# Transformer stack with differential attention, mLSTM, gated delta rule and sparse attention

A Trainium2 kernel in raw Bass, and a series of changes to it. Each change is traced through the code, then its result is given.

The kernel keeps the residual stream in `H` and a normalised copy in `U`, both as eight chunks of 128 rows by 256 tokens, and runs each layer's feed-forward, attention, mLSTM, delta-rule and sparse-attention parts over reused units of `arena`. Python generators append instructions to one `Queue` per engine, and `together` interleaves two generators at their `yield` points. Every counted instruction raises its engine's semaphore by one and returns a token, and `emit` places a `wait_ge` for each semaphore among the tokens an instruction names, unless its engine has already waited for that value. Weights arrive by DMA in a ring of three `slots`, matmul results go to eight PSUM banks split over the rings `L`, `S` and `X`, and `Ring.take` hands out the readers that the next writer must wait for. Reuse of whole regions is ordered by `now()`, which names the latest count of the PE, DVE, ACT and Pool queues.

## The inputs

The reference program's inputs, by name, type and shape:

~~~text
x: float32 [1, 256, 1024]
c: float32 [1, 1024]
w_ada: float32 [1, 1024, 9216]
b_ada: float32 [1, 9216]
g_ff1: float32 [1, 1024]
w1_gate: float32 [1, 1024, 2816]
w1_up: float32 [1, 1024, 2816]
w1_down: float32 [1, 2816, 1024]
g_mix: float32 [1, 1024]
w_in: float32 [1, 1024, 7168]
lambda_q1: float32 [1, 64]
lambda_k1: float32 [1, 64]
lambda_q2: float32 [1, 64]
lambda_k2: float32 [1, 64]
g_subln: float32 [1, 128]
conv_w: float32 [1, 4, 1024]
conv_b: float32 [1, 1024]
w_mq: float32 [1, 4, 256, 256]
w_mk: float32 [1, 4, 256, 256]
w_mv: float32 [1, 4, 256, 256]
w_if: float32 [1, 3, 4, 256, 8]
b_if: float32 [1, 8]
ml_skip: float32 [1, 1024]
g_mlnorm: float32 [1, 1024]
w_proj_a: float32 [1, 1024, 1024]
w_proj_b: float32 [1, 1024, 1024]
w_out: float32 [1, 1024, 1024]
g_ff2: float32 [1, 1024]
w2_gate: float32 [1, 1024, 2816]
w2_up: float32 [1, 1024, 2816]
w2_down: float32 [1, 2816, 1024]
g_final: float32 [1024]
c_2: float32 [1, 1024]
rel_bias_2: float32 [32, 16]
ada_w_2: float32 [2, 1024, 3072]
ada_b_2: float32 [2, 3072]
norm_g_2: float32 [2, 1024]
a_in_w_2: float32 [1, 1024, 4112]
a_conv_w_2: float32 [1, 4, 3072]
a_A_log_2: float32 [1, 8]
a_dt_bias_2: float32 [1, 8]
a_onorm_g_2: float32 [1, 128]
a_out_w_2: float32 [1, 1024, 1024]
kv_norm_g_2: float32 [1024]
kv_w_2: float32 [1024, 768]
cmp_pos_k_2: float32 [32, 64]
cmp_pos_v_2: float32 [32, 64]
cmp_k_w1_2: float32 [2048, 256]
cmp_k_w2_2: float32 [256, 64]
cmp_v_w1_2: float32 [2048, 256]
cmp_v_w2_2: float32 [256, 64]
b_in_w_2: float32 [1, 1024, 4144]
b_out_w_2: float32 [1, 1024, 1024]
final_g_2: float32 [1024]
~~~

## The kernel

This version passes the check below. Parts that the changes do not touch are left out, as marked.

~~~python
from contextlib import ExitStack
import numpy as np
import concourse.bass as bass
from concourse import mybir
P = 128
T = 256
D = 1024
DFF = 2816
F32 = mybir.dt.float32
ALU = mybir.AluOpType
ACT = mybir.ActivationFunctionType
AX = mybir.AxisListType
NEG = -1e30
EPS = 1e-6
UNIT = 2080
SLOT = 4096
NSLOT = 3
VEC = [("c", 8), ("b_ada", 72), ("g_ff1", 8), ("g_mix", 8), ("g_subln", 1), ("conv_w", 32), ("conv_b", 8),
       ("ml_skip", 8), ("g_mlnorm", 8), ("g_ff2", 8), ("g_final", 8), ("c_2", 8), ("ada_b_2", 48),
       ("norm_g_2", 16), ("a_conv_w_2", 96), ("a_onorm_g_2", 1), ("kv_norm_g_2", 8), ("final_g_2", 8),
       ("cmp_pos_k_2", 16), ("cmp_pos_v_2", 16), ("w_if", 192), ("cmp_k_w2_2", 128), ("cmp_v_w2_2", 128),
       ("b_i", 1), ("b_f", 1), ("a_dt_bias_2", 1), ("a_A_log_2", 1), ("lam", 256), ("rel_bias_2", 16)]
CST = [("ident", 128), ("ones", 128), ("mean", 128), ("rot", 128), ("cos", 256), ("sin", 256), ("mblk", 256),
# ... lines 24 to 30 left out
VO, VN = offsets(VEC)
CO, CN = offsets(CST)
# ... lines 33 to 117 left out
class Queue:
    def __init__(self, sem):
        self.sem, self.n, self.items = sem, 0, []
    def __call__(self, fn, *waits, count=True):
        if count:
            self.n += 1
        self.items.append((flat(waits), fn, (self.sem, 1) if count else None))
        return (self.sem, self.n)
    def dma(self, fn, sem, *waits):
        self.items.append((flat(waits), fn, (sem, 16)))
    def emit(self, eng):
        seen = {}
        for waits, fn, inc in self.items:
            need = {}
            for s, v in waits:
                if v > max(seen.get(id(s), 0), need.get(id(s), (s, 0))[1]):
                    need[id(s)] = (s, v)
            for k, (s, v) in need.items():
                eng.wait_ge(s, v)
                seen[k] = v
            ins = fn(eng) if fn is not None else None
            if inc is not None:
                ins.then_inc(*inc)
def flat(x):
    if x is None:
        return []
    if isinstance(x, list) or (isinstance(x, tuple) and not (len(x) == 2 and isinstance(x[1], int))):
        return [y for e in x for y in flat(e)]
    return [x]
class Ring:
    def __init__(self, bufs):
        self.bufs, self.i, self.readers = bufs, -1, [[] for _ in bufs]
    def take(self):
        self.i = (self.i + 1) % len(self.bufs)
        assert self.readers[self.i] is not None, "still in use"
        r, self.readers[self.i] = self.readers[self.i], None
        return self.bufs[self.i], r, self.i
    def give(self, i, *toks):
        self.readers[i] = flat(toks)
def together(*gens):
    gens = list(gens)
    while gens:
        for g in list(gens):
            try:
                next(g)
            except StopIteration:
                gens.remove(g)
def run(gen):
    for _ in gen:
        pass
def build(nc, a, out, scratch):
    ctx = ExitStack()
    with ctx:
        def sb(name, shape):
            return ctx.enter_context(nc.sbuf_tensor(name, shape, F32))
        def sem(name):
            return ctx.enter_context(nc.semaphore(name))
# ... lines 175 to 177 left out
        H = sb("H", [P, 8, T])
        U = sb("U", [P, 8, T])
# ... lines 180 to 187 left out
        banks = [ctx.enter_context(nc.psum_tensor(f"ps{i}", [P, 512], F32)) for i in range(8)]
        L = Ring([b[:, :] for b in banks[0:3]])
        S = Ring([b[:, :] for b in banks[3:5]])
        X = Ring([b[:, :] for b in banks[5:8]])
        TA = Ring([tmpA[:, i, :] for i in range(3)])
        TB = Ring([tmpB[:, i, :] for i in range(3)])
        TC = Ring([tmpC[:, i, :] for i in range(2)])
        def V(name, r=P):
            o, n = VO[name]
            return vec[0:r, o:o + n]
        def C(name, r=P):
            o, n = CO[name]
            return cst[0:r, o:o + n]
        def B(i, n=2048):
            return arena[:, i * UNIT:i * UNIT + n]
        def B3(i):
            return B(i).rearrange("p (c t) -> p c t", t=T)
        def now():
            return [(q.sem, q.n) for q in (pe, dve, act, pool)]
        dbg_n = [0]
        def dump(ap):
            name = f"dbg{dbg_n[0]}"
            dbg_n[0] += 1
            n = 1
            for x in ap.shape[1:]:
                n *= x
            t = nc.dram_tensor(name, tuple(ap.shape), F32, kind="ExternalOutput").ap()
            sd = sem("s_" + name)
            sp.dma(lambda e: e.dma_start(t, ap), sd, now())
            for q in (pe, dve, act, pool, sp):
                q.items.append(([(sd, 16)], None, None))
        ident = C("ident")
        lvl = C("lvl").rearrange("p (n i) -> p n i", n=7)
        selc = C("selc").rearrange("p (h m) -> p h m", h=8)
        selr = C("selr", 8).rearrange("p (h m) -> p h m", h=8)
        mtri = C("mtri")
        mblk = C("mblk")
        s_vec, s_cst = sem("s_vec"), sem("s_cst")
        s_x = sem("s_x")
        sp.dma(lambda e: e.dma_start(vec[:, :], a["vec"]), s_vec)
        sp.dma(lambda e: e.dma_start(cst[:, :], a["cst"]), s_cst)
        vec_in, cst_in = (s_vec, 16), (s_cst, 16)
        sp.dma(lambda e: e.dma_start(H[:, :, :], a["xT"].rearrange("(c p) t -> p c t", p=P)), s_x)
        x_in = (s_x, 16)
        s_slot = [sem(f"s_slot{i}") for i in range(NSLOT)]
        slot_n = [0] * NSLOT
        ring = Ring([slots[:, i, :] for i in range(NSLOT)])
# ... lines 235 to 245 left out
        def mm(out_, lhsT, rhs, *waits, start=True, stop=True, count=False):
            return pe(lambda e: e.matmul(out_, lhsT, rhs, start=start, stop=stop), *waits, count=count)
        def tr(out_, in_, n, *waits, count=False):
            return pe(lambda e: e.transpose(out_, in_, ident[0:n, 0:n]), *waits, count=count)
        def actv(out_, in_, f, *waits, **kw):
            return act(lambda e: e.activation(out_, in_, f, **kw), *waits)
        def tt(q, out_, i0, i1, op, *waits):
            return q(lambda e: e.tensor_tensor(out_, i0, i1, op), *waits)
        def ts(q, out_, i0, s1, s2, op0, op1, *waits):
            if op1 is None:
                return q(lambda e: e.tensor_scalar(out_, i0, s1, None, op0), *waits)
            return q(lambda e: e.tensor_scalar(out_, i0, s1, s2, op0, op1), *waits)
# ... lines 258 to 272 left out
        def ada(w, first, blocks, vec0, bias):
            for b0 in range(blocks[0], blocks[1], 4):
                (wv,), arrived, si = load((0, w[:, b0 * P:(b0 + 4) * P]))
                ps, rd, pi = L.take()
                for j in range(4):
                    done = group(ps[:, j:j + 1],
                                 [(wv[:, k, j * P:(j + 1) * P], cs[:, vec0 + k:vec0 + k + 1]) for k in range(8)],
                                 None, [rd, arrived, cs_rdy] if j == 0 else None, count=j == 3)
                ring.give(si, done)
                c0 = first + b0
                tok = tt(dve, mods[:, c0:c0 + 4], ps[:, 0:4], bias[:, b0:b0 + 4], ALU.add, done, vec_in)
                L.give(pi, tok)
                for j in range(4):
                    mod_rdy[c0 + j] = tok
                yield
        def normed(gcol, sc0, sh0, dst, src_rdy, dst_free, tag):
            A = sm[:, 32 + 8 * tag:40 + 8 * tag]
            if sc0 is not None:
                a_rdy = stt(A, mods[:, sc0:sc0 + 8], 1.0, gcol, ALU.add, ALU.mult, mod_rdy[sc0 + 7], now())
            for c2 in range(4):
                tb, rd, bi = TA.take()
                sq = actv(tb[:, :].rearrange("p (c t) -> p c t", t=T), H[:, 2 * c2:2 * c2 + 2, :], ACT.Square, rd,
                          src_rdy[2 * c2:2 * c2 + 2])
                if c2 == 0:
                    ps, rd, pi = X.take()
                for j in range(2):
                    last = mm(ps[:, 0:T], C("mean"), tb[:, j * T:(j + 1) * T], rd if c2 + j == 0 else None, sq, cst_in,
                              start=c2 + j == 0, stop=c2 == 3 and j == 1, count=j == 1)
                TA.give(bi, last)
            sq = actv(rstd[:, :], ps[:, 0:T], ACT.Sqrt, last, eps_rdy, now(), bias=eps)
            X.give(pi, sq)
            r = dve(lambda e: e.reciprocal(rstd[:, :], rstd[:, :]), sq)
            toks = []
            for c in range(8):
                tk = tt(dve, dst[:, c, :], H[:, c, :], rstd[:, :], ALU.mult, r, dst_free if c == 0 else None)
                if sc0 is not None:
                    tk = actv(dst[:, c, :], dst[:, c, :], ACT.Identity, tk, a_rdy, mod_rdy[sh0 + 7],
                              scale=A[:, c:c + 1], bias=mods[:, sh0 + c:sh0 + c + 1])
                toks.append(tk)
            return toks
# ... lines 313 to 325 left out
        def linear(w, c0, cols, rhs, rdy, epi, width=512):
            kc = w.shape[0] // P
            for b in range(0, cols, width):
                if kc * width <= SLOT:
                    (wv,), arrived, si = load((0, w[:, c0 + b:c0 + b + width]))
                    pieces = [(wv, arrived, si, 0, kc)]
                else:
                    hk = kc // 2
                    pieces = []
                    for n in range(2):
                        (wv,), arrived, si = load((0, w[n * hk * P:(n + 1) * hk * P, c0 + b:c0 + b + width]))
                        pieces.append((wv, arrived, si, n * hk, hk))
                for j2 in range(width // 256):
                    ps, rd, pi = L.take()
                    for j in range(2):
                        o = j2 * 256 + j * 128
                        prs, rr = [], []
                        for wv, arrived, si, k0, n in pieces:
                            for k in range(n):
                                prs.append((wv[:, k, o:o + P], rhs[:, k0 + k, :]))
                                rr.append([arrived, rdy[k0 + k]])
                        done = group(ps[:, j * T:(j + 1) * T], prs, rr, rd, count=j == 1)
                    if j2 == width // 256 - 1:
                        for p in pieces:
                            ring.give(p[2], done)
                    L.give(pi, epi((b + j2 * 256) // 256, ps, done))
                    yield
        def ffn(wg, wu, wd, u_rdy, gate0, h_rdy):
            free = now()
            actT = arena[:, 0:22 * T].rearrange("p (c t) -> p c t", t=T)
            rdy = []
            for b in range(11):
                (g_, u_), arrived, si = load((0, wg[:, b * 256:(b + 1) * 256]), (2048, wu[:, b * 256:(b + 1) * 256]))
                for j in range(2):
                    ps, rd, pi = L.take()
                    group(ps[:, 0:T], [(g_[:, k, j * P:(j + 1) * P], U[:, k, :]) for k in range(8)],
                          [[arrived, u_rdy[k]] for k in range(8)], rd)
                    done = group(ps[:, T:2 * T], [(u_[:, k, j * P:(j + 1) * P], U[:, k, :]) for k in range(8)],
                                 None, None, count=True)
                    tb, rd, bi = TB.take()
                    tk = actv(tb[:, 0:T], ps[:, 0:T], ACT.Tanh, done, rd, scale=0.5)
                    tk = stt(tb[:, T:512], tb[:, 0:T], 1.0, ps[:, 0:T], ALU.add, ALU.mult, tk)
                    tk = tt(dve, actT[:, 2 * b + j, :], tb[:, T:512], ps[:, T:512], ALU.mult, tk, free)
                    TB.give(bi, tk)
                    L.give(pi, tk)
                    rdy.append(tk)
                ring.give(si, done)
                yield
            gq = ts(dve, sm[:, 96:104], mods[:, gate0:gate0 + 8], 0.25, None, ALU.mult, None, mod_rdy[gate0 + 7], now())
            def epi(pair, ps, done):
                for j in range(2):
                    c = 2 * pair + j
                    h_rdy[c] = stt(H[:, c, :], ps[:, j * T:(j + 1) * T], sm[:, 96 + c:97 + c], H[:, c, :],
                                   ALU.mult, ALU.add, done, gq, h_rdy[c])
                return h_rdy[c]
            yield from linear(wd, 0, D, actT, rdy, epi, width=256)
        def rows_rsqrt(srcs, rowof, nrow, scale, e, post, dst8, sq_to=None):
            ps, rd, pi = X.take()
            for n, (s, tk) in enumerate(srcs):
# ... lines 385 to 388 left out
                TC.give(bi, last)
            tk = ts(dve, dst8, ps[0:8, 0:T], scale / post ** 2, e / post ** 2, ALU.mult, ALU.add, last, now())
            X.give(pi, tk)
            tk = actv(dst8, dst8, ACT.Sqrt, tk)
            return dve(lambda en: en.reciprocal(dst8, dst8), tk)
        run(ada(a["w_ada"], 0, (0, 16), 0, V("b_ada")))
        h_rdy = [x_in] * 8
        u_rdy = normed(V("g_ff1"), 8, 0, U, h_rdy, None, 0)
        together(ffn(a["w1_gate"], a["w1_up"], a["w1_down"], u_rdy, 16, h_rdy), ada(a["w_ada"], 0, (16, 40), 0, V("b_ada")))
        dump(mods[:, 0:40]); dump(H[:, :, :])
        u_rdy = normed(V("g_mix"), 32, 24, U, h_rdy, now(), 1)
        lv = V("lam", 1)
        l1 = tt(dve, tmpA[0:1, 0, 0:128], lv[:, 0:128], lv[:, 128:256], ALU.mult, now())
        l2 = dve(lambda e: e.tensor_reduce(sm[0:1, 106:108], tmpA[0:1, 0, 0:128].rearrange("p (a n) -> p a n", a=2), AX.X, ALU.add), l1)
        TA.give(0, l2)
        l2 = actv(sm[0:1, 106:108], sm[0:1, 106:108], ACT.Exp, l2)
        l2 = stt(sm[0:1, 108:109], sm[0:1, 106:107], -1.0, sm[0:1, 107:108], ALU.mult, ALU.add, l2)
        l2 = ts(dve, sm[0:1, 108:109], sm[0:1, 108:109], -(0.8 - 0.6), None, ALU.add, None, l2)
        ps, rd, pi = X.take()
        l2 = mm(ps[:, 0:1], C("ones", 1), sm[0:1, 108:109], rd, l2, count=True)
        lam_rdy = actv(sm[:, 109:110], ps[:, 0:1], ACT.Copy, l2)
        X.give(pi, lam_rdy)
        nlam = sm[:, 109:110]
        w_in = a["w_in"]
        QR, KR, YA = B3(0), B3(1), B3(3)
        VA = B(2).rearrange("p (i n) -> p i n", i=2)
# ... lines 415 to 451 left out
        EB = sb("EB", [P, 2, 2, 384])
        AB = sb("AB", [P, 2, 384])
        AT = sb("AT", [P, 2, 384])
# ... lines 455 to 459 left out
        TILES = [(0, 0, 128, 128), (1, 128, 384, 0)]
# ... lines 461 to 468 left out
        def diff_attention():
            ya_rdy = []
            for h in range(8):
                ev, erd, ei = eb.take()
                s_, srd, s_i = stR.take()
                mx = []
                for c in range(2):
                    ps, rd, pi = S.take()
                    q = QR[64 * c:64 * c + 64, h, :]
                    k = KR[64 * c:64 * c + 64, h, :]
                    mm(ps[:, 0:128], q[:, 0:128], k[:, 0:128], rd, qk_rdy[("q", h)], qk_rdy[("k", h)])
                    done = mm(ps[:, 128:384], q[:, 128:256], k[:, 0:256], count=True)
                    for i, a0, a1, m0 in TILES:
                        tk = dve(lambda e, ps=ps, a0=a0, a1=a1, m0=m0, c=c, i=i, ev=ev, s_=s_: e.tensor_tensor_reduce(
                            ev[:, c, a0:a1], ps[:, a0:a1], mblk[:, m0:256], 0.125, NEG, ALU.add, ALU.max,
                            s_[:, 2 * c + i:2 * c + i + 1]), done, erd, srd)
                    S.give(pi, tk)
                    mx.append(tk)
                nm = ts(dve, s_[:, 4:8], s_[:, 0:4], -1.0, None, ALU.mult, None, mx)
                yield
                for c in range(2):
                    for i, a0, a1, m0 in TILES:
                        n = 2 * c + i
                        ex = actv(ev[:, c, a0:a1], ev[:, c, a0:a1], ACT.Exp, nm, bias=s_[:, 4 + n:5 + n],
                                  accum_out=s_[:, 8 + n:9 + n])
                r = dve(lambda e, s_=s_: e.reciprocal(s_[:, 12:16], s_[:, 8:12]), ex)
                r = ts(dve, s_[:, 14:16], s_[:, 14:16], nlam, None, ALU.mult, None, r, lam_rdy)
                a_, ard, ai = ab.take()
                for i, a0, a1, m0 in TILES:
                    tk = ts(dve, a_[:, a0:a1], ev[:, 0, a0:a1], s_[:, 12 + i:13 + i], None, ALU.mult, None, r, ard)
                    tk = stt(a_[:, a0:a1], ev[:, 1, a0:a1], s_[:, 14 + i:15 + i], a_[:, a0:a1], ALU.mult, ALU.add, tk)
                eb.give(ei, tk)
                stR.give(s_i, tk)
                yield
                aT, tk, ti, trd = transposed3(a_, tk)
                ab.give(ai, trd)
                ps, rd, pi = S.take()
                mm(ps[:, 0:T], VA[:, 0, h * P:(h + 1) * P], aT[:, 0:T], rd, tk, va_rdy, start=True, stop=False)
                done = mm(ps[:, 128:T], VA[:, 1, h * P:(h + 1) * P], aT[:, 256:384], start=False, stop=True, count=True)
                at.give(ti, done)
                tk = actv(YA[:, h, :], ps[:, 0:T], ACT.Copy, done, free0)
                S.give(pi, tk)
                ya_rdy.append(tk)
                yield
            r8 = rows[0:8, 0, :]
            rk = rows_rsqrt([(YA[:, h, :], ya_rdy[h]) for h in range(8)], list(range(8)), 8, 1.0 / 128, EPS, 0.8, r8)
            yield
            for h in range(8):
                ps, rd, pi = X.take()
                done = mm(ps[:, 0:T], selr[:, h, :], r8, rd, rk, count=True)
                tk = stt(YA[:, h, :], YA[:, h, :], V("g_subln"), ps[:, 0:T], ALU.mult, ALU.mult, done)
                X.give(pi, tk)
                out_rdy["ya", h] = tk
                if h % 2:
                    yield
        rows = sb("rows", [16, 8, T])
        out_rdy = {}
        XM = arena[:, 4 * UNIT:5 * UNIT].rearrange("p (c t) -> p c t", t=260)
        XC, OP = B3(5), B3(6)
        hw = sb("hw", [P, 40 + 96])
        hw1 = ts(dve, hw[:, 0:40], vec[:, VO["conv_w"][0]:VO["conv_w"][0] + 40], 0.5, None, ALU.mult, None)
        hw2 = ts(dve, hw[:, 40:136], V("a_conv_w_2"), 0.5, None, ALU.mult, None)
        z1 = dve(lambda e: e.memset(XM[:, :, 0:3], 0.0), free0)
# ... lines 532 to 545 left out
        def xm_epi(pair, ps, done):
            tk = actv(XM[:, 2 * pair:2 * pair + 2, 3:259], ps.rearrange("p (c t) -> p c t", t=T), ACT.Copy, done, free0)
            for c in (2 * pair, 2 * pair + 1):
                xm_rdy[c] = tk
                xc_rdy[c] = conv_silu(XM[:, c, :], [tk, z1], lambda k, c=c: hw[:, 8 * k + c:8 * k + c + 1], XC[:, c, :],
                                      hw[:, 32 + c:33 + c], hw1)
            return tk
        def tanh_epi(dst, rdy):
            def epi(pair, ps, done):
                tk = actv(dst[:, 2 * pair:2 * pair + 2, :], ps.rearrange("p (c t) -> p c t", t=T), ACT.Tanh, done, scale=0.5)
                rdy[2 * pair] = rdy[2 * pair + 1] = tk
                return tk
            return epi
        def seq(*gens):
            for g in gens:
                yield from g
        together(diff_attention(), seq(linear(w_in, 3 * D, D, U, u_rdy, xm_epi),
                                       linear(w_in, 4 * D, D, U, u_rdy, tanh_epi(OP, op_rdy)),
                                       ada(a["w_ada"], 0, (40, 72), 0, V("b_ada"))))
        dump(YA)
        dump(XC)
        MQ, MK, MVT, HC = B3(0), B3(1), B3(2), B3(2)
        MV = B(7).rearrange("p (i n) -> p i n", i=2)
        GA, GB = B3(8), B3(9)
        ga_rdy, gb_rdy = [None] * 8, [None] * 8
        YB = HC
        wif = V("w_if").rearrange("p (t h c g) -> p t h c g", t=3, h=4, c=2)
        gcol = sb("gcol", [P, 2, 20])
        xmv = XM[:, :, 3:259]
        def mlstm():
            free = now()
            (wq, wk), arrived, si = load((0, a["w_mq"]), (2048, a["w_mk"]))
            (wv,), arrived2, si2 = load((0, a["w_mv"]))
            q_r, k_r, vt_r, v_r = {}, {}, {}, {}
            for h in range(4):
                for w, arr, src, rdy, dst, rr in ((wq, arrived, XC, xc_rdy, MQ, q_r), (wk, arrived, XC, xc_rdy, MK, k_r),
                                                  (wv, arrived2, xmv, xm_rdy, MVT, vt_r)):
                    ps, rd, pi = L.take()
                    for e2 in range(2):
                        done = group(ps[:, e2 * T:(e2 + 1) * T],
                                     [(w[:, 2 * h + k, e2 * P:(e2 + 1) * P], src[:, 2 * h + k, :]) for k in range(2)],
                                     [[arr, rdy[2 * h + k]] for k in range(2)], rd, count=e2 == 1)
                    tk = actv(dst[:, 2 * h:2 * h + 2, :], ps.rearrange("p (c t) -> p c t", t=T), ACT.Copy, done, free)
                    L.give(pi, tk)
                    rr[h] = tk
                ps, rd, pi = L.take()
                for i in range(2):
                    done = group(ps[:, i * T:(i + 1) * T],
                                 [(xmv[:, 2 * h + k, i * P:(i + 1) * P], wv[:, 2 * h + k, :]) for k in range(2)],
                                 [[arrived2, xm_rdy[2 * h + k]] for k in range(2)], rd, count=i == 1)
                tk = tt_copy(MV[:, :, h * T:(h + 1) * T], ps.rearrange("p (i n) -> p i n", i=2), done, free)
                L.give(pi, tk)
                v_r[h] = tk
            ring.give(si, done)
            ring.give(si2, done)
            gtok = gcol[:, :, 0:8]
            ps, rd, pi = X.take()
            for i in range(2):
                prs, rr = [], []
                for t3, (buf, r_) in enumerate(((MQ, q_r), (MK, k_r), (MVT, vt_r))):
                    for h in range(4):
                        for c2 in range(2):
                            prs.append((buf[:, 2 * h + c2, i * P:(i + 1) * P], wif[:, t3, h, c2, :]))
                            rr.append(r_[h])
                done = group(ps[:, 8 * i:8 * i + 8], prs, rr, rd, count=i == 1)
            tk = tt_copy(gtok, ps[:, 0:16].rearrange("p (i g) -> p i g", i=2), done, free)
            X.give(pi, tk)
            gates_done = done
# ... lines 614 to 618 left out
            R = rows
# ... lines 620 to 630 left out
            tk2 = actv(R[0:4, 5, :], R[0:4, 5, :], ACT.Exp, tk2)
            tk3 = ts(dve, R[0:4, 4, :], R[0:4, 2, :], -1.0, None, ALU.mult, None, tk)
            ps, rd, pi = X.take()
            for i in range(2):
# ... lines 635 to 639 left out
            for h in range(4):
                ps, rd, pi = X.take()
                bc = mm(ps, selr[0:4, h, :], R[0:4, 4:6, :], rd, tk2, tk3, count=True)
                w_, wrd, wi = TA.take()
                xs = tt(dve, w_[:, 0:T], ps[:, 0:T], mtri[:, 0:T], ALU.add, bc, wrd)
                xs = tt(dve, w_[:, T:384], ps[:, 128:T], mtri[:, 256:384], ALU.add)
                em, emrd, emi = TB.take()
                emr = actv(em[:, 0:T], ps[:, T:512], ACT.Copy, bc, xs, emrd)
                X.give(pi, xs, emr)
                actv(w_[:, 0:T], w_[:, 0:T], ACT.Exp, xs, gs, bias=gcol[:, 0, 8 + h:9 + h])
                wr = actv(w_[:, T:384], w_[:, T:384], ACT.Exp, bias=gcol[:, 1, 8 + h:9 + h])
                sp_, rd, si_ = S.take()
                group(sp_[:, 0:T], [(MK[:, 2 * h + c, 0:P], MQ[:, 2 * h + c, :]) for c in range(2)], [[q_r[h], k_r[h]]] * 2, rd)
                done = group(sp_[:, T:384], [(MK[:, 2 * h + c, P:T], MQ[:, 2 * h + c, P:T]) for c in range(2)], None, None, count=True)
# ... lines 654 to 682 left out
            for h in range(4):
                ps, rd, pi = X.take()
                done = mm(ps[:, 0:T], selr[:, h, :], r8, rd, rk, count=True)
                for e2 in range(2):
                    c = 2 * h + e2
                    tk = stt(HC[:, c, :], HC[:, c, :], sm[:, 112 + c:113 + c], ps[:, 0:T], ALU.mult, ALU.mult, done, hg)
                    tk2 = stt(HC[:, c, :], XC[:, c, :], sm[:, 120 + c:121 + c], HC[:, c, :], ALU.mult, ALU.add, tk, hg)
                    tk3 = stt(HC[:, c, :], OP[:, c, :], 1.0, HC[:, c, :], ALU.add, ALU.mult, tk2, op_rdy[c])
                    out_rdy["yb", c] = tk3
                X.give(pi, tk)
                yield
        def tt_copy(o, i, *waits):
            return dve(lambda e: e.tensor_copy(o, i), *waits)
        one_row = rows[0:8, 7, :]
        one_rdy = dve(lambda e: e.memset(one_row, 1.0))
        together(mlstm(), seq(linear(w_in, 5 * D, D, U, u_rdy, tanh_epi(GA, ga_rdy)),
                              linear(w_in, 6 * D, D, U, u_rdy, tanh_epi(GB, gb_rdy)),
                              ada(a["ada_w1"], 72, (0, 24), 8, V("ada_b_2")[:, 0:24])))
        dump(YB)
        MG = B3(0)
        mg_rdy = [None] * 8
        freem = now()
        def epi_a(pair, ps, done):
            for j in range(2):
                c = 2 * pair + j
# ... lines 708 to 710 left out
        def epi_b(pair, ps, done):
# ... lines 712 to 719 left out
            return tk
        run(linear(a["w_proj_a"], 0, D, YA, [out_rdy["ya", c] for c in range(8)], epi_a))
        run(linear(a["w_proj_b"], 0, D, YB, [out_rdy["yb", c] for c in range(8)], epi_b))
        def residual(scale_cols, scale_rdy):
            def epi(pair, ps, done):
                for j in range(2):
                    c = 2 * pair + j
                    h_rdy[c] = stt(H[:, c, :], ps[:, j * T:(j + 1) * T], scale_cols[:, c:c + 1], H[:, c, :],
                                   ALU.mult, ALU.add, done, scale_rdy, h_rdy[c])
                return h_rdy[c]
            return epi
        g2 = ts(dve, sm[:, 128:136], mods[:, 40:48], 0.5, None, ALU.mult, None, mod_rdy[47])
        run(linear(a["w_out"], 0, D, MG, mg_rdy, residual(sm[:, 128:136], g2)))
        u_rdy = normed(V("g_ff2"), 56, 48, U, h_rdy, now(), 2)
        together(ffn(a["w2_gate"], a["w2_up"], a["w2_down"], u_rdy, 64, h_rdy), ada(a["ada_w2"], 96, (0, 24), 8, V("ada_b_2")[:, 24:48]))
        dump(H[:, :, :])
        n_rdy = normed(None, None, None, U, h_rdy, now(), 3)
        h_rdy = [ts(dve, H[:, c, :], U[:, c, :], V("g_final")[:, c:c + 1], None, ALU.mult, None, n_rdy[c]) for c in range(8)]
        dump(H[:, :, :])
        u_rdy = normed(V("norm_g_2")[:, 0:8], 80, 72, U, h_rdy, now(), 4)
        free = now()
        wa = a["a_in_w_2"]
        R = rows
        gb_ = sb("gb_", [P, 2, 32])
        (wv,), arrived, si = load((0, wa[:, 4096:4112]))
# ... lines 745 to 750 left out
        QG, KG, VG, ZG = B3(0), B3(1), B3(2), B3(3)
# ... lines 752 to 755 left out
        def conv_epi(pair, ps, done):
            pd, rd, di = padr.take()
            cp = actv(pd[:, :, 3:259], ps.rearrange("p (c t) -> p c t", t=T), ACT.Copy, done, rd)
            for j in range(2):
                c = 2 * pair + j
                dst = (QG, KG, VG)[c // 8][:, c % 8, :]
                cv_rdy[c] = conv_silu(pd[:, j, :], [cp, z2], lambda k, c=c: hw[:, 40 + 24 * k + c:41 + 24 * k + c], dst,
                                      None, [free, hw2])
            padr.give(di, cv_rdy[c])
            return cp
        g_tok = {}
        def delta_gates():
            ps, rd, pi = X.take()
            for i in range(2):
                tr(ps[0:8, i * P:(i + 1) * P], gb_[:, i, 0:8], P, rd if i == 0 else None, gtok)
            for i in range(2):
                done = tr(ps[0:8, T + i * P:T + (i + 1) * P], gb_[:, i, 8:16], P, count=i == 1)
            bt0 = actv(R[0:8, 1, :], ps[0:8, 0:T], ACT.Tanh, done, free, scale=0.5)
            bt = ts(dve, R[0:8, 1, :], R[0:8, 1, :], 1.0, 0.5, ALU.add, ALU.mult, bt0)
            ak = ts(dve, R[0:8, 2, :], ps[0:8, T:512], V("a_dt_bias_2", 8), None, ALU.add, None, done, bt0)
            X.give(pi, ak)
            tk = actv(R[0:8, 3, :], R[0:8, 2, :], ACT.Abs, ak)
            tk = actv(R[0:8, 3, :], R[0:8, 3, :], ACT.Exp, tk, scale=-1.0)
            tk = actv(R[0:8, 3, :], R[0:8, 3, :], ACT.Ln, tk, bias=1.0)
            el = actv(sm[0:8, 136:137], V("a_A_log_2", 8), ACT.Exp)
            tk = stt(R[0:8, 2, :], R[0:8, 2, :], 0.0, R[0:8, 3, :], ALU.max, ALU.add, tk)
            tk = ts(dve, R[0:8, 2, :], R[0:8, 2, :], sm[0:8, 136:137], -1.0, ALU.mult, ALU.mult, tk, el)
            gc = dve(lambda e: e.tensor_tensor_scan(R[0:8, 3, :], one_row[0:8, :], R[0:8, 2, :], 0.0, ALU.mult, ALU.add), tk)
            ps, rd, pi = X.take()
            for i in range(2):
                tr(ps[:, 16 * i:16 * i + 8], R[0:8, 1, i * P:(i + 1) * P], 8, rd if i == 0 else None, bt, gc)
                done = tr(ps[:, 16 * i + 8:16 * i + 16], R[0:8, 3, i * P:(i + 1) * P], 8, count=i == 1)
            pv = ps[:, 0:32].rearrange("p (i g) -> p i g", i=2)
            tk = tt_copy(gb_[:, :, 16:24], pv[:, :, 0:8], done)
            tk = ts(dve, gb_[:, :, 24:32], pv[:, :, 8:16], -1.0, None, ALU.mult, None, done)
            X.give(pi, tk)
            g_tok["tok"] = tk
            g_tok["beta"], g_tok["gc"] = bt, gc
            yield
        MT = arena[:, 6 * UNIT:6 * UNIT + 3072].rearrange("p (h n) -> p h n", h=8)
        ATT = arena[:, 6 * UNIT + 3072:6 * UNIT + 6144].rearrange("p (h n) -> p h n", h=8)
        VB = B(4).rearrange("p (h i n) -> p h i n", h=8, i=2)
        DM = B(5).rearrange("p (u n) -> p u n", u=16)
        DT = B(9).rearrange("p (u n) -> p u n", u=16)
        P1 = B(2).rearrange("p (u n) -> p u n", u=16)
        UU = B(1).rearrange("p (h i n) -> p h i n", h=8, i=2)
        OG = B3(0)
# ... lines 803 to 852 left out
        def silu_epi(dst, rdy, w):
            def epi(pair, ps, done):
                tb, rd, bi = TC.take()
                th = actv(tb, ps, ACT.Tanh, done, rd, scale=0.5)
                tk = stt(dst[:, 2 * pair:2 * pair + 2, :], tb.rearrange("p (c t) -> p c t", t=T), 1.0,
                         ps.rearrange("p (c t) -> p c t", t=T), ALU.add, ALU.mult, th, w)
                TC.give(bi, tk)
                rdy[2 * pair] = rdy[2 * pair + 1] = tk
                return tk
            return epi
        together(delta(), linear(wa, 3 * D, D, U, u_rdy, silu_epi(ZG, zg_rdy, free)))
        dump(QG); dump(KG); dump(VG); dump(rows[0:8, 0:5, :]); dump(MT); dump(ATT)
        freei = now()
        d_rdy = {}
        def inverse(g):
            def mt(u):
                h, i = u // 2, u % 2
                return MT[:, h, 256:384] if i else MT[:, h, 0:128]
            us = list(range(4 * g, 4 * g + 4))
            sl = slice(4 * g, 4 * g + 4)
            rdy = [mt_rdy[2 * g], mt_rdy[2 * g + 1]]
            idb = ident.unsqueeze(1).to_broadcast([P, 4, P])
            p1_rd = None
            dk = ek = None
            for n in range(7):
                mkb = lvlN[:, n, :].unsqueeze(1).to_broadcast([P, 4, P])
                ps, rd, pi = XX[g % 2].take()
                for j, u in enumerate(us):
                    done = mm(ps[:, j * P:(j + 1) * P], mt(u), ident if n == 0 else DM[:, u, :], rd if j == 0 else None,
                              rdy, dk, count=j == 3)
                pk = tt(dve, P1[:, sl, :], ps.rearrange("p (u n) -> p u n", u=4), mkb, ALU.mult, done, freei if n == 0 else None)
                XX[g % 2].give(pi, pk)
                yield
                if n == 0:
                    dk = tt(pool, DM[:, sl, :], idb, P1[:, sl, :], ALU.subtract, pk, freei)
                    t1 = None
                    for j, u in enumerate(us):
                        t1 = tt(pool, DT[:, u, :], mt(u), lvl[:, 0, :], ALU.mult, rdy, freei)
                    ek = tt(pool, DT[:, sl, :], idb, DT[:, sl, :], ALU.subtract, t1)
                    continue
                pa, rda, ia = XX[g % 2].take()
                for j, u in enumerate(us):
                    done = mm(pa[:, j * P:(j + 1) * P], DT[:, u, :], P1[:, u, :], rda if j == 0 else None, pk, ek, count=j == 3)
                pb, rdb, ib = XX[g % 2].take()
                for j, u in enumerate(us):
                    done2 = mm(pb[:, j * P:(j + 1) * P], P1[:, u, :], DT[:, u, :], rdb if j == 0 else None, pk, count=j == 3)
                dk = tt(dve, DM[:, sl, :], DM[:, sl, :], pa.rearrange("p (u n) -> p u n", u=4), ALU.subtract, done, dk)
                XX[g % 2].give(ia, dk)
                ek = tt(dve, DT[:, sl, :], DT[:, sl, :], pb.rearrange("p (u n) -> p u n", u=4), ALU.subtract, done2, ek)
                XX[g % 2].give(ib, ek)
                yield
            d_rdy[g] = [dk, ek]
        lvlN = B(1, 896).rearrange("p (n i) -> p n i", n=7)
        bfree = now()
        for n in range(7):
            ps, rd, pi = X.take()
            tk = tr(ps[:, 0:P], lvl[:, n, :], P, rd, count=True)
            lk = tt_copy(lvlN[:, n, :], ps[:, 0:P], tk, bfree)
            X.give(pi, lk)
        freei = now()
        XX = [Ring([b[:, :] for b in banks[0:4]]), Ring([b[:, :] for b in banks[4:8]])]
        first_in = [freei] * 4
        for r in XX:
            r.readers = [freei] * 4
        together(inverse(0), inverse(1))
        together(inverse(2), inverse(3))
        dump(DM); dump(DT)
        after = now()
        for r in (L, S, X):
            r.readers = [after] * len(r.bufs)
        og_rdy = [None] * 8
        def delta_out(h0):
            for h in range(h0, 8, 2):
                u = 2 * h
                ps, rd, pi = X.take()
                done = mm(ps[:, 0:P], DT[:, u, :], VB[:, h, 0, :], rd, vb_rdy[h], after, count=True)
                uk = actv(UU[:, h, 0, :], ps[:, 0:P], ACT.Copy, done, after)
                X.give(pi, uk)
                yield
                ps, rd, pi = X.take()
                done = mm(ps[:, 0:P], MT[:, h, P:T], UU[:, h, 0, :], rd, uk, count=True)
                rk = tt(dve, VB[:, h, 1, :], VB[:, h, 1, :], ps[:, 0:P], ALU.subtract, done)
                X.give(pi, rk)
# ... lines 936 to 948 left out
        together(delta_out(0), delta_out(1))
        r8 = rows[0:8, 0, :]
        rk = rows_rsqrt([(OG[:, h, :], og_rdy[h]) for h in range(8)], list(range(8)), 8, 1.0 / 128, EPS, 0.5, r8)
        y_rdy = []
        for h in range(8):
            ps, rd, pi = X.take()
            done = mm(ps[:, 0:T], selr[:, h, :], r8, rd, rk, count=True)
            tk = stt(OG[:, h, :], OG[:, h, :], V("a_onorm_g_2"), ps[:, 0:T], ALU.mult, ALU.mult, done)
            X.give(pi, tk)
            y_rdy.append(tt(pool, OG[:, h, :], OG[:, h, :], ZG[:, h, :], ALU.mult, tk, zg_rdy[h]))
        run(linear(a["a_out_w_2"], 0, D, OG, y_rdy, residual(mods[:, 88:96], mod_rdy[95])))
        dump(H[:, :, :])
        n_rdy = normed(None, None, None, U, h_rdy, now(), 5)
        SK = B3(0)
        free = now()
        A2 = sm[:, 144:152]
        a2 = stt(A2, mods[:, 104:112], 1.0, V("norm_g_2")[:, 8:16], ALU.add, ALU.mult, mod_rdy[111])
        s_rdy, u_rdy = [], []
        for c in range(8):
            s_rdy.append(actv(SK[:, c, :], U[:, c, :], ACT.Copy, n_rdy[c], free, scale=V("kv_norm_g_2")[:, c:c + 1]))
            u_rdy.append(ts(dve, U[:, c, :], U[:, c, :], A2[:, c:c + 1], mods[:, 96 + c:97 + c], ALU.mult, ALU.add,
                            s_rdy[c], a2, mod_rdy[103]))
        BT = arena[:, 6 * UNIT:6 * UNIT + 4096].rearrange("p (h n) -> p h n", h=16)
        s_bt = sem("s_bt")
        skew = bass.AP(tensor=scratch.tensor, offset=127, ap=[[383, P], [P * 384, 16], [1, T]])
        sp.dma(lambda e: e.dma_start(BT, skew), s_bt, [(s, 16 * n) for s, n in zip(s_br, (8, 8))], free)
        bt_rdy = (s_bt, 16)
        KW = arena[:, 9 * UNIT:9 * UNIT + 1024].rearrange("p (b g t) -> p b g t", b=2, g=2)
        VW = arena[:, 9 * UNIT + 1024:9 * UNIT + 1536].rearrange("p (b i n) -> p b i n", b=2, i=2)
        BLK = arena[:, 8 * UNIT:8 * UNIT + 960].rearrange("p (s m g n) -> p s m g n", s=2, m=16, g=2)
        HK = arena[:, 8 * UNIT + 960:8 * UNIT + 1080].rearrange("p (s c n) -> p s c n", s=2, c=2)
        KC = arena[:, 8 * UNIT + 1080:8 * UNIT + 1110].rearrange("p (g n) -> p g n", g=2)
        VC = arena[0:15, 8 * UNIT + 1110:8 * UNIT + 1110 + 128]
# ... lines 982 to 1062 left out
        QN, YN = B3(1), B3(5)
        ZS = [B3(2), B3(3), B3(4)]
# ... lines 1065 to 1073 left out
        def zhalf(hf):
            for b in range(3):
                def epi(pair, ps, done, b=b):
                    return silu_epi(ZS[b], zs_rdy[b], free)(pair + 2 * hf, ps, done)
                yield from linear(wb, D * (1 + b) + 512 * hf, 512, U, u_rdy, epi)
# ... lines 1079 to 1086 left out
        CE = sb("CE", [P, 2, 24])
        CT = rows[:, 1:3, :]
# ... lines 1089 to 1092 left out
        def nsa(j):
            g = j // 4
            for b in (1, 2, 0):
                op_, ord_, oi = X.take()
                for half in range(2):
# ... lines 1098 to 1103 left out
                    if b:
# ... lines 1105 to 1108 left out
                        E = ev[:, 0, :]
                        tiles = [(0, 0, 128, BT[:, h, 128:256]), (1, 128, 384, BT[:, h, :])]
                    else:
# ... lines 1112 to 1115 left out
                        E = ev
# ... lines 1117 to 1143 left out
                    else:
# ... lines 1145 to 1152 left out
                        mm(op_[lo:lo + 64, 0:128], VC[0:7, 64 * g:64 * g + 64], ct[0:7, 0:128], ord_ if half == 0 else None, c1, cmp_rdy)
                        od = mm(op_[lo:lo + 64, 128:256], VC[0:15, 64 * g:64 * g + 64], ct[0:15, 128:256], count=True)
                        ctR.give(ci, od)
                    yield
                zr = zs_rdy[b][j]
                if b == 1:
                    yk = tt(dve, YN[:, j, :], op_[:, 0:T], ZS[b][:, j, :], ALU.mult, od, zr, free)
                    X.give(oi, yk)
                else:
                    tb, rd, bi = TB.take()
                    tk = tt(dve, tb[:, 0:T], op_[:, 0:T], ZS[b][:, j, :], ALU.mult, od, zr, rd)
                    X.give(oi, tk)
                    yk = tt(pool, YN[:, j, :], YN[:, j, :], tb[:, 0:T], ALU.add, tk, yk)
                    TB.give(bi, yk)
            y_rdy[j] = yk
        dump(BT); dump(KW); dump(KC); dump(VC)
        run(zhalf(0))
        together(seq(nsa(0), nsa(1), nsa(2), nsa(3)), zhalf(1))
        run(seq(nsa(4), nsa(5), nsa(6), nsa(7)))
        dump(YN)
        run(linear(a["b_out_w_2"], 0, D, YN, y_rdy, residual(mods[:, 112:120], mod_rdy[119])))
        n_rdy = normed(None, None, None, U, h_rdy, now(), 6)
        s_out = sem("s_out")
        for c in range(8):
            tk = ts(dve, U[:, c, :], U[:, c, :], V("final_g_2")[:, c:c + 1], None, ALU.mult, None, n_rdy[c])
            sp.dma(lambda e, c=c: e.dma_start(out[c * P:(c + 1) * P, :], U[:, c, :]), s_out, tk)
        sp.items.append(([(s_out, 128)] + [(s, 128) for s in s_br], None, None))
        block = ctx.enter_context(nc.Block())
        block.sync(lambda e: sp.emit(e))
        block.tensor(lambda e: pe.emit(e))
        block.vector(lambda e: dve.emit(e))
        block.scalar(lambda e: act.emit(e))
        block.gpsimd(lambda e: pool.emit(e))
def kernel(**inputs):
    import concourse.bacc as _bacc
# ... lines 1188 to 1200 left out
    for n, v in arrays.items():
        v = np.ascontiguousarray(v)
        feed[f"in_{n}"] = v
        aps[n] = nc.dram_tensor(f"in_{n}", v.shape, F32, kind="ExternalInput").ap()
    out = nc.dram_tensor("out_T", (D, T), F32, kind="ExternalOutput").ap()
    scratch = nc.dram_tensor("bias_rows", (16, P, 384), F32, kind="Internal").ap()
# ... lines 1207 to 1210 left out
~~~

## The check

Each version is built for the chip and then run in the instruction-level simulator with its race detector on. The run must end, and the outputs must be finite and agree with the reference within bounds. A version can fail by a data race (a PSUM bank conflict among them), a semaphore race, a deadlock, NaN or inf, wrong values, a read of memory that it has not written, or a refusal by the build. The simulator fills memory that was never written with NaN and refuses most reads of bytes that still belong to an earlier tile.

## Change 1, to the kernel above

This one passes the check and is taken as given; some later changes start from it.

~~~diff
--- before.py
+++ after.py
@@ -149,9 +149,7 @@
         self.bufs, self.i, self.readers = bufs, -1, [[] for _ in bufs]
     def take(self):
         self.i = (self.i + 1) % len(self.bufs)
-        assert self.readers[self.i] is not None, "still in use"
-        r, self.readers[self.i] = self.readers[self.i], None
-        return self.bufs[self.i], r, self.i
+        return self.bufs[self.i], self.readers[self.i], self.i
     def give(self, i, *toks):
         self.readers[i] = flat(toks)
 def together(*gens):
@@ -204,18 +202,6 @@
             return B(i).rearrange("p (c t) -> p c t", t=T)
         def now():
             return [(q.sem, q.n) for q in (pe, dve, act, pool)]
-        dbg_n = [0]
-        def dump(ap):
-            name = f"dbg{dbg_n[0]}"
-            dbg_n[0] += 1
-            n = 1
-            for x in ap.shape[1:]:
-                n *= x
-            t = nc.dram_tensor(name, tuple(ap.shape), F32, kind="ExternalOutput").ap()
-            sd = sem("s_" + name)
-            sp.dma(lambda e: e.dma_start(t, ap), sd, now())
-            for q in (pe, dve, act, pool, sp):
-                q.items.append(([(sd, 16)], None, None))
         ident = C("ident")
         lvl = C("lvl").rearrange("p (n i) -> p n i", n=7)
         selc = C("selc").rearrange("p (h m) -> p h m", h=8)
@@ -395,7 +381,6 @@
         h_rdy = [x_in] * 8
         u_rdy = normed(V("g_ff1"), 8, 0, U, h_rdy, None, 0)
         together(ffn(a["w1_gate"], a["w1_up"], a["w1_down"], u_rdy, 16, h_rdy), ada(a["w_ada"], 0, (16, 40), 0, V("b_ada")))
-        dump(mods[:, 0:40]); dump(H[:, :, :])
         u_rdy = normed(V("g_mix"), 32, 24, U, h_rdy, now(), 1)
         lv = V("lam", 1)
         l1 = tt(dve, tmpA[0:1, 0, 0:128], lv[:, 0:128], lv[:, 128:256], ALU.mult, now())
@@ -562,8 +547,6 @@
         together(diff_attention(), seq(linear(w_in, 3 * D, D, U, u_rdy, xm_epi),
                                        linear(w_in, 4 * D, D, U, u_rdy, tanh_epi(OP, op_rdy)),
                                        ada(a["w_ada"], 0, (40, 72), 0, V("b_ada"))))
-        dump(YA)
-        dump(XC)
         MQ, MK, MVT, HC = B3(0), B3(1), B3(2), B3(2)
         MV = B(7).rearrange("p (i n) -> p i n", i=2)
         GA, GB = B3(8), B3(9)
@@ -698,7 +681,6 @@
         together(mlstm(), seq(linear(w_in, 5 * D, D, U, u_rdy, tanh_epi(GA, ga_rdy)),
                               linear(w_in, 6 * D, D, U, u_rdy, tanh_epi(GB, gb_rdy)),
                               ada(a["ada_w1"], 72, (0, 24), 8, V("ada_b_2")[:, 0:24])))
-        dump(YB)
         MG = B3(0)
         mg_rdy = [None] * 8
         freem = now()
@@ -732,10 +714,8 @@
         run(linear(a["w_out"], 0, D, MG, mg_rdy, residual(sm[:, 128:136], g2)))
         u_rdy = normed(V("g_ff2"), 56, 48, U, h_rdy, now(), 2)
         together(ffn(a["w2_gate"], a["w2_up"], a["w2_down"], u_rdy, 64, h_rdy), ada(a["ada_w2"], 96, (0, 24), 8, V("ada_b_2")[:, 24:48]))
-        dump(H[:, :, :])
         n_rdy = normed(None, None, None, U, h_rdy, now(), 3)
         h_rdy = [ts(dve, H[:, c, :], U[:, c, :], V("g_final")[:, c:c + 1], None, ALU.mult, None, n_rdy[c]) for c in range(8)]
-        dump(H[:, :, :])
         u_rdy = normed(V("norm_g_2")[:, 0:8], 80, 72, U, h_rdy, now(), 4)
         free = now()
         wa = a["a_in_w_2"]
@@ -861,7 +841,6 @@
                 return tk
             return epi
         together(delta(), linear(wa, 3 * D, D, U, u_rdy, silu_epi(ZG, zg_rdy, free)))
-        dump(QG); dump(KG); dump(VG); dump(rows[0:8, 0:5, :]); dump(MT); dump(ATT)
         freei = now()
         d_rdy = {}
         def inverse(g):
@@ -872,7 +851,6 @@
             sl = slice(4 * g, 4 * g + 4)
             rdy = [mt_rdy[2 * g], mt_rdy[2 * g + 1]]
             idb = ident.unsqueeze(1).to_broadcast([P, 4, P])
-            p1_rd = None
             dk = ek = None
             for n in range(7):
                 mkb = lvlN[:, n, :].unsqueeze(1).to_broadcast([P, 4, P])
@@ -911,12 +889,10 @@
             X.give(pi, lk)
         freei = now()
         XX = [Ring([b[:, :] for b in banks[0:4]]), Ring([b[:, :] for b in banks[4:8]])]
-        first_in = [freei] * 4
         for r in XX:
             r.readers = [freei] * 4
         together(inverse(0), inverse(1))
         together(inverse(2), inverse(3))
-        dump(DM); dump(DT)
         after = now()
         for r in (L, S, X):
             r.readers = [after] * len(r.bufs)
@@ -957,7 +933,6 @@
             X.give(pi, tk)
             y_rdy.append(tt(pool, OG[:, h, :], OG[:, h, :], ZG[:, h, :], ALU.mult, tk, zg_rdy[h]))
         run(linear(a["a_out_w_2"], 0, D, OG, y_rdy, residual(mods[:, 88:96], mod_rdy[95])))
-        dump(H[:, :, :])
         n_rdy = normed(None, None, None, U, h_rdy, now(), 5)
         SK = B3(0)
         free = now()
@@ -1165,11 +1140,9 @@
                     yk = tt(pool, YN[:, j, :], YN[:, j, :], tb[:, 0:T], ALU.add, tk, yk)
                     TB.give(bi, yk)
             y_rdy[j] = yk
-        dump(BT); dump(KW); dump(KC); dump(VC)
         run(zhalf(0))
         together(seq(nsa(0), nsa(1), nsa(2), nsa(3)), zhalf(1))
         run(seq(nsa(4), nsa(5), nsa(6), nsa(7)))
-        dump(YN)
         run(linear(a["b_out_w_2"], 0, D, YN, y_rdy, residual(mods[:, 112:120], mod_rdy[119])))
         n_rdy = normed(None, None, None, U, h_rdy, now(), 6)
         s_out = sem("s_out")
~~~

## Change 2, on top of change 1

~~~diff
--- before.py
+++ after.py
@@ -149,7 +149,9 @@
         self.bufs, self.i, self.readers = bufs, -1, [[] for _ in bufs]
     def take(self):
         self.i = (self.i + 1) % len(self.bufs)
-        return self.bufs[self.i], self.readers[self.i], self.i
+        assert self.readers[self.i] is not None, "still in use"
+        r, self.readers[self.i] = self.readers[self.i], None
+        return self.bufs[self.i], r, self.i
     def give(self, i, *toks):
         self.readers[i] = flat(toks)
 def together(*gens):
@@ -750,10 +752,10 @@
                 tr(ps[0:8, i * P:(i + 1) * P], gb_[:, i, 0:8], P, rd if i == 0 else None, gtok)
             for i in range(2):
                 done = tr(ps[0:8, T + i * P:T + (i + 1) * P], gb_[:, i, 8:16], P, count=i == 1)
-            bt0 = actv(R[0:8, 1, :], ps[0:8, 0:T], ACT.Tanh, done, free, scale=0.5)
-            bt = ts(dve, R[0:8, 1, :], R[0:8, 1, :], 1.0, 0.5, ALU.add, ALU.mult, bt0)
-            ak = ts(dve, R[0:8, 2, :], ps[0:8, T:512], V("a_dt_bias_2", 8), None, ALU.add, None, done, bt0)
-            X.give(pi, ak)
+            bt = actv(R[0:8, 1, :], ps[0:8, 0:T], ACT.Tanh, done, free, scale=0.5)
+            bt = ts(dve, R[0:8, 1, :], R[0:8, 1, :], 1.0, 0.5, ALU.add, ALU.mult, bt)
+            ak = ts(dve, R[0:8, 2, :], ps[0:8, T:512], V("a_dt_bias_2", 8), None, ALU.add, None, done)
+            X.give(pi, ak, bt)
             tk = actv(R[0:8, 3, :], R[0:8, 2, :], ACT.Abs, ak)
             tk = actv(R[0:8, 3, :], R[0:8, 3, :], ACT.Exp, tk, scale=-1.0)
             tk = actv(R[0:8, 3, :], R[0:8, 3, :], ACT.Ln, tk, bias=1.0)
~~~

The change restores the assertion and the reset to `None` in `Ring.take`, and in `delta_gates` drops `bt0` from the waits of `ak` and gives the bank back with `ak` and `bt`. Two things are to be checked: whether the ACT Tanh and the DVE op for `ak` access the bank of `ps` at separate times, and whether every `Ring` slot has been given back before its next `take`.

Four transposes fill one bank of `X`: columns 0 to 255 for the Tanh and 256 to 511 for `ak`, on partitions 0 to 7. The Tanh waits for `done`. Next on DVE stands the `ts` over `R[0:8, 1, :]`, which waits for the Tanh's token, and `ak` is queued behind it on DVE. `emit` puts that `wait_ge` into DVE's own stream, and the Trainium skill's page "PSUM — Partial Sum Buffer" states that the VectorE queue is strict FIFO. So `ak` reads the bank only after the Tanh has completed. `X.give(pi, ak, bt)` names two DVE tokens, and `bt` already implies the end of the ACT read, so the bank's next matmul is ordered behind both readers.

In `delta_gates` the first bank of `X` is given back before the second `X.take()`, so one of three is held at a time. Elsewhere the diff moves no `take` or `give`: their sequence is that of the kernel above, which builds under the same assertion and whose `dump` calls neither. No slot is `None` when it is taken.

Verdict: it passes the check.

Result: the version passed the check.

## Change 3, on top of change 1

This one passes the check and is taken as given; a later change starts from it.

~~~diff
--- before.py
+++ after.py
@@ -149,7 +149,9 @@
         self.bufs, self.i, self.readers = bufs, -1, [[] for _ in bufs]
     def take(self):
         self.i = (self.i + 1) % len(self.bufs)
-        return self.bufs[self.i], self.readers[self.i], self.i
+        assert self.readers[self.i] is not None, "still in use"
+        r, self.readers[self.i] = self.readers[self.i], None
+        return self.bufs[self.i], r, self.i
     def give(self, i, *toks):
         self.readers[i] = flat(toks)
 def together(*gens):
~~~

## Change 4, to the kernel above

~~~diff
--- before.py
+++ after.py
@@ -562,8 +562,6 @@
         together(diff_attention(), seq(linear(w_in, 3 * D, D, U, u_rdy, xm_epi),
                                        linear(w_in, 4 * D, D, U, u_rdy, tanh_epi(OP, op_rdy)),
                                        ada(a["w_ada"], 0, (40, 72), 0, V("b_ada"))))
-        dump(YA)
-        dump(XC)
         MQ, MK, MVT, HC = B3(0), B3(1), B3(2), B3(2)
         MV = B(7).rearrange("p (i n) -> p i n", i=2)
         GA, GB = B3(8), B3(9)
@@ -698,7 +696,6 @@
         together(mlstm(), seq(linear(w_in, 5 * D, D, U, u_rdy, tanh_epi(GA, ga_rdy)),
                               linear(w_in, 6 * D, D, U, u_rdy, tanh_epi(GB, gb_rdy)),
                               ada(a["ada_w1"], 72, (0, 24), 8, V("ada_b_2")[:, 0:24])))
-        dump(YB)
         MG = B3(0)
         mg_rdy = [None] * 8
         freem = now()
~~~

The change deletes the dumps of `YA` and `XC` before `mlstm` and the dump of `YB` after it. Two things are to be checked: whether the writes of `mlstm` to `MQ`, `MK`, `MVT` and `rows` wait for the accesses `diff_attention` made to the same bytes, and whether the writes to `MG` wait for the last reads of `MQ`.

`diff_attention` uses units 0 to 3 as `QR`, `KR`, `VA` and `YA`, and row 0 of `rows`. `mlstm` evaluates `free = now()` in its first step, after all of these accesses have been queued, so `free` names the last count of PE, DVE, ACT and Pool. The ACT copies into `MQ`, `MK` and `MVT`, units 0 to 2, wait for `done, free`, and the DVE copy into `MV` waits for `free` too. The printed writes to `rows` in `mlstm`, on ACT and DVE, stand behind those waits in their streams. The memset of `one_row` touches row 7, not row 0.

`MG` is unit 0, as `MQ` is. The printed reads of `MQ`, for the gates and for `sp_`, are matmuls. `linear` over `w_proj_a` hands `epi_a` a bank together with `done`, the last matmul of a group queued behind all of `mlstm`. The Trainium skill's page "TensorE: Matmul & The Clock Gate" states that matmuls complete in program order, so `done` means that the reads of `MQ` have ended before that bank's result can go to `MG`.

Verdict: it passes the check.

Result: the version passed the check.

## Change 5, on top of change 3

~~~diff
--- before.py
+++ after.py
@@ -498,7 +498,7 @@
                 ya_rdy.append(tk)
                 yield
             r8 = rows[0:8, 0, :]
-            rk = rows_rsqrt([(YA[:, h, :], ya_rdy[h]) for h in range(8)], list(range(8)), 8, 1.0 / 128, EPS, 0.8, r8)
+            rk = rows_rsqrt([(YA[:, h, :], ya_rdy[h]) for h in range(8)], list(range(8)), 8, 1.0 / 128, EPS, 0.2, r8)
             yield
             for h in range(8):
                 ps, rd, pi = X.take()
@@ -853,6 +853,7 @@
             sl = slice(4 * g, 4 * g + 4)
             rdy = [mt_rdy[2 * g], mt_rdy[2 * g + 1]]
             idb = ident.unsqueeze(1).to_broadcast([P, 4, P])
+            p1_rd = None
             dk = ek = None
             for n in range(7):
                 mkb = lvlN[:, n, :].unsqueeze(1).to_broadcast([P, 4, P])
@@ -891,6 +892,7 @@
             X.give(pi, lk)
         freei = now()
         XX = [Ring([b[:, :] for b in banks[0:4]]), Ring([b[:, :] for b in banks[4:8]])]
+        first_in = [freei] * 4
         for r in XX:
             r.readers = [freei] * 4
         together(inverse(0), inverse(1))
~~~

The change passes 0.2 in place of 0.8 as `post` to `rows_rsqrt` in `diff_attention`, and adds the names `p1_rd` and `first_in`. Two things are to be checked: whether neither `p1_rd` nor `first_in` alters a wait or an instruction in `inverse`, and whether the factor that `post` puts into `r8` and so into `YA` is the one the reference applies.

`inverse` and the lines around `XX` are printed in full. `p1_rd` is assigned and never read. `first_in` builds a list from the existing `freei` and is never read; the rings get their readers from `r.readers = [freei] * 4`. Neither name reaches a wait or an instruction.

`rows_rsqrt` multiplies the sum of squares by `scale / post ** 2`, adds `e / post ** 2`, then takes Sqrt and reciprocal. The row is therefore `post / sqrt(sum / 128 + EPS)`. With 0.8 the factor on the sum is 1.5625 / 128, with 0.2 it is 25 / 128: sixteen times as much under the root, so `r8` falls to a quarter. The matmul with `selr` spreads `r8`, and the `stt` with `V("g_subln")` multiplies it into every chunk of `YA`.

The lambda line adds `-(0.8 - 0.6)`, so the initial lambda is 0.2, and differential attention scales its normalised heads by one minus that, 0.8. `YA` goes straight into `linear(a["w_proj_a"], ...)` and through `w_out` onto `H`, with no printed normalisation of `YA` in between to cancel the factor. The output is finite but wrong.

Verdict: it gives wrong values.

Result: the version gave wrong values.

~~~text
output 0 (1, 256, 1024): relative error 1.128e+00 (under 2e-2 is asked for); farthest at (0, 139, 740): -22.66582679748535 for 9.02311897277832
~~~
